# A change to a kernel

A Trainium2 kernel in Tile. Each change is traced through the code before it is run; then its result is given, and at the end why.

## The inputs

From the reference program:

~~~python
D_MODEL = 1024
BATCH = 1
SEQ = 2048
DEPTH = 1
HEAD_DIM = D_MODEL // 16
ATTN_HEADS = 6
ATTN_WIDTH = ATTN_HEADS * HEAD_DIM
ATTN_PATTERNS = ((128, 1), (512, 4), (2048, 16))
HEADS_PER_PATTERN = ATTN_HEADS // len(ATTN_PATTERNS)
CONV_GROUPS = 4
CONV_WIDTH = CONV_GROUPS * HEAD_DIM
CONV_TAPS = 31
LRU_HEADS = 6
LRU_WIDTH = LRU_HEADS * HEAD_DIM
LRU_CONV_TAPS = 4
LRU_C = 8.0
MIX_WIDTH = ATTN_WIDTH + CONV_WIDTH + LRU_WIDTH
D_FF = 4 * D_MODEL
RMS_EPS = 1e-6
LN_EPS = 1e-5
Q0 = 0
K0 = Q0 + ATTN_WIDTH
V0 = K0 + ATTN_WIDTH
CA0 = V0 + ATTN_WIDTH
CG0 = CA0 + CONV_WIDTH
LG0 = CG0 + CONV_WIDTH
LX0 = LG0 + LRU_WIDTH
IN_COLS = LX0 + LRU_WIDTH
kernel_name = "hymba_style_conv_dilattn_rglru_block"
_drawn_inputs = setup_inputs
def setup_inputs(seed: int = 0) -> dict:
    key = jax.random.key(seed)
    ks = jax.random.split(key, 20)
    n = jax.random.normal
    f32 = jnp.float32
    x = n(ks[0], (BATCH, SEQ, D_MODEL), f32)
    norm1_g = 1.0 + 0.02 * n(ks[1], (DEPTH, D_MODEL), f32)
    w_in = n(ks[2], (DEPTH, D_MODEL, IN_COLS), f32) * D_MODEL ** -0.5
    conv_dw_w = n(ks[3], (DEPTH, CONV_TAPS, CONV_WIDTH), f32) * CONV_TAPS ** -0.5
    conv_dw_b = 0.02 * n(ks[4], (DEPTH, CONV_WIDTH), f32)
    conv_ln_g = 1.0 + 0.02 * n(ks[5], (DEPTH, CONV_WIDTH), f32)
    conv_ln_b = 0.02 * n(ks[6], (DEPTH, CONV_WIDTH), f32)
    lru_conv_w = n(ks[7], (DEPTH, LRU_CONV_TAPS, LRU_WIDTH), f32) * LRU_CONV_TAPS ** -0.5
    lru_conv_b = 0.02 * n(ks[8], (DEPTH, LRU_WIDTH), f32)
    blk = LRU_WIDTH // LRU_HEADS
    lru_wa = n(ks[9], (DEPTH, LRU_HEADS, blk, blk), f32) * blk ** -0.5
    lru_ba = 0.02 * n(ks[10], (DEPTH, LRU_WIDTH), f32)
    lru_wx = n(ks[11], (DEPTH, LRU_HEADS, blk, blk), f32) * blk ** -0.5
    lru_bx = 0.02 * n(ks[12], (DEPTH, LRU_WIDTH), f32)
    a_c = jax.random.uniform(ks[13], (DEPTH, LRU_WIDTH), f32, 0.9, 0.999)
    a0 = a_c ** (1.0 / LRU_C)
    lru_lambda = jnp.log(a0) - jnp.log1p(-a0)
    w_out = n(ks[14], (DEPTH, MIX_WIDTH, D_MODEL), f32) * MIX_WIDTH ** -0.5
    norm2_g = 1.0 + 0.02 * n(ks[15], (DEPTH, D_MODEL), f32)
    w_up = n(ks[16], (DEPTH, D_MODEL, D_FF), f32) * D_MODEL ** -0.5
    w_down = n(ks[17], (DEPTH, D_FF, D_MODEL), f32) * D_FF ** -0.5
    final_g = 1.0 + 0.02 * n(ks[18], (D_MODEL,), f32)
    return {"x": x, "norm1_g": norm1_g, "w_in": w_in, "conv_dw_w": conv_dw_w, "conv_dw_b": conv_dw_b,
            "conv_ln_g": conv_ln_g, "conv_ln_b": conv_ln_b, "lru_conv_w": lru_conv_w, "lru_conv_b": lru_conv_b,
            "lru_wa": lru_wa, "lru_ba": lru_ba, "lru_wx": lru_wx, "lru_bx": lru_bx, "lru_lambda": lru_lambda,
            "w_out": w_out, "norm2_g": norm2_g, "w_up": w_up, "w_down": w_down, "final_g": final_g}
def setup_inputs(seed=0):
    import zlib
    import numpy as np
    out = dict(_drawn_inputs(seed))
    spreads = {}
    factors = {'norm1_g': 5.126,
     'conv_dw_b': 31.836,
     'conv_ln_g': 59.464,
     'conv_ln_b': 64.0,
     'lru_ba': 21.866,
     'lru_bx': 43.41,
     'norm2_g': 10.456,
     'final_g': 25.334,
     'lru_conv_b': 5.156}
    for name, (base, spread) in spreads.items():
        noise = np.random.default_rng([zlib.crc32(name.encode()), seed]).standard_normal(out[name].shape)
        drawn = base * np.exp(spread * noise) if base else spread * noise
        out[name] = __import__('jax').numpy.asarray(drawn.astype(out[name].dtype))
    for name, factor in factors.items():
        out[name] = (out[name] * factor).astype(out[name].dtype)
    return out
~~~

## The kernel

This version passes the check below. Parts that the changes do not touch are left out, as marked.

~~~python
import numpy as np
import concourse.bass as bass
import concourse.tile as tile
from concourse import mybir
F32 = mybir.dt.float32
F32R = mybir.dt.float32r
AF = mybir.ActivationFunctionType
OP = mybir.AluOpType
PSUM = bass.MemoryType.PSUM
P = 128
D = 1024
S = 2048
HS = 1024
NB = 512
KT = D // P
F = 4096
HD = 64
KH = KT // 2
TCKW = {"schedule_with_timeline_sim": False}
FT = F // P
NSET = FT // 2
MEAN = 256.0 / D
RMS_EPS = 1e-6
LN_EPS = 1e-5
TAPS = 31
LTAPS = 4
PATTERNS = ((128, 1), (512, 4), (2048, 16))
MASK = -1.0e30
LOW = -10_000_000
Q_T, K_T, V_T, CA_T, CG_T, LG_T, LX_T = 0, 3, 6, 9, 11, 13, 16
MIX_ORDER = [3, 4, 5, 6, 7, 0, 1, 2]
COLUMN_ORDER = ([11, 9, 12, 10, 0, 3, -1, 1, 4, 2, 5, 16, 13, 17, 14, 18, 15],
                [11, 9, 12, 10, 0, 3, 1, 4, 2, 5, 16, 13, 17, -1, 14, 18, 15])
VW = 3 * P
A11, A12, A22, S1, S2, S3, S4, A21 = range(8)
OUT_SHARE, UP_SHARE, DOWN_SHARE = 0.7, 1.0, 1.0
T_AT = ((2, 3), (16, 17), (8, 9), (10, 11), (12, 13), (14, 15))
S_AT = ((0, 1), (4, 5), (6, 7), (18, 19), (20, 21), (22, 23))
PRODUCTS = (1, 2, 7, 6, 4, 5, 3)
MOVING = {1: A11, 2: A12, 7: S3, 6: S2, 4: A22, 5: S1, 3: S4}
VEC = {}
# ... lines 42 to 47 left out
VEC_N = _n
CONST_N = 6 * 256 + P
# ... lines 50 to 70 left out
def body(tc, xt, w_in, w_v, w_out, w_up, w_down, vecs, lru_wa, lru_wx, consts, out):
    nc = tc.nc
    pools = {}
    def pool(name, bufs, space=None, **kw):
        if space is not None:
            kw["space"] = space
        cm = tc.tile_pool(name=name, bufs=bufs, **kw)
        pools[name] = cm
        return cm.__enter__()
    def close(*names):
        for name in names:
            pools.pop(name).__exit__(None, None, None)
# ... lines 83 to 85 left out
    pool("edge", 1, side="right").tile([P, 8], F32, name="edge")
# ... lines 87 to 89 left out
    rounded = [(xa if i < 6 else xb).tile([P, 4 * HS], F32R, name=f"rounded{i}") for i in range(7)]
# ... lines 91 to 94 left out
    def X(i):
        return rounded[i // 4][:, i % 4 * HS:(i % 4 + 1) * HS]
    def ring(tiles):
        at = [0]
        def take():
            at[0] += 1
            return tiles[(at[0] - 1) % len(tiles)]
        return take
    slot = ring([X(i) for i in range(24)])
    wide_ring = ring([X(24 + i // 2)[:, i % 2 * NB:(i % 2 + 1) * NB] for i in range(8)])
    tmp_tile = ring([fp.tile([P, NB], F32, name=f"tmp{i}") for i in range(3)])
    raw_tile = ring([fp.tile([P, NB], F32, name=f"raw{i}") for i in range(5)])
    row_tile = ring([fp.tile([P, HS], F32, name=f"row{i}") for i in range(2)])
    def z_tile():
        return zp.tile([P, HS], F32, name="z", tag="Z")
    def wide_tile():
        return wp.tile([P, HS + 32], F32, name="wide", tag="W")
    def work(h):
        return wide_tile() if h == 0 else mtile()
    def mtile():
        return mp.tile([P, 544], F32, name="m", tag="M")
    def work_pair(h):
        if h == 0:
            t = wp.tile([P, HS + 32], F32R, name="wr", tag="W")
            return t[:, :NB], t[:, NB:HS]
        return tuple(mp.tile([P, 544], F32R, name="mr", tag="M")[:, :NB] for _ in range(2))
    def main_bank():
        return pm.tile([P, NB], F32, name="mm", tag="mm")
    def mix_bank():
        return px.tile([P, NB], F32, name="mb", tag="mb")
    def conv_bank():
        return pc.tile([P, NB], F32, name="cb", tag="cb")
    def low():
        return tc.high_priority(offset=LOW)
    def first():
        return tc.high_priority()
# ... lines 131 to 135 left out
    oscr = tc.dram_tile([3, P, S], F32, name="oscr")
    sscr = tc.dram_tile([3, S, 4], F32, name="sscr")
    rscr = tc.dram_tile([S], F32, name="rscr")
    wscr = tc.dram_tile([3, 2, S], F32, name="wscr")
    mscr = tc.dram_tile([8, P, S], F32, name="mscr")
    xscr = tc.dram_tile([KT, P, S], F32, name="xscr")
    nscr = tc.dram_tile([2, HS], F32, name="nscr")
# ... lines 143 to 149 left out
    ident = cst.tile([P, P], F32, name="ident")
    ones_d = cst.tile([P, P], F32, name="ones_d")
    ones_cr = cst.tile([P, P], F32R, name="ones_cr")
    vec = cst.tile([P, VEC_N], F32, name="vec")
    nc.sync.dma_start(vec, vecs)
    nc.gpsimd.memset(ones_d, 1.0 / D)
    nc.scalar.activation(ones_cr, ones_d, AF.Copy, scale=D / 256.0)
    eps_r = cst.tile([P, 1], F32, name="eps_r")
    nc.gpsimd.memset(eps_r, RMS_EPS)
    eps_l = cst.tile([P, 1], F32, name="eps_l")
    nc.gpsimd.memset(eps_l, LN_EPS)
    rcol = [cst.tile([P, HS // P], F32, name=f"rcol{h}") for h in range(2)]
    splus = cst.tile([P, 16], F32, name="splus")
    stat = [cst.tile([P, 96], F32, name=f"stat{h}") for h in range(2)]
    ncol = [cst.tile([P, 48], F32, name=f"ncol{h}") for h in range(2)]
    def v(name, i=0, n=1):
        at = VEC[name][0] + i
        return vec[:, at:at + n]
    def setup():
        for m, w in enumerate((lru_wa, lru_wx)):
            raw = wide_tile()[:, :3 * P]
            nc.gpsimd.memset(raw, 0.0)
            for t in range(3):
                for j in range(2):
                    nc.sync.dma_start(raw[j * HD:(j + 1) * HD, t * P + j * HD:t * P + (j + 1) * HD], w[2 * t + j])
            gh, gl = X(22)[:, m * 3 * P:(m + 1) * 3 * P], X(23)[:, m * 3 * P:(m + 1) * 3 * P]
            split(raw, gh, gl)
# ... lines 177 to 179 left out
        zero = cst.tile([P, 32], F32, name="zero")
# ... lines 181 to 187 left out
        nc.scalar.activation(w[0], lam, AF.Abs)
        nc.scalar.activation(w[0], w[0], AF.Exp, scale=-1.0)
        nc.vector.tensor_scalar(w[1], w[0], 2.0, None, op0=OP.add)
        nc.vector.reciprocal(w[1], w[1])
# ... lines 192 to 201 left out
        nc.vector.tensor_scalar(w[4], w[2], -8.0, None, op0=OP.mult)
    def split(raw, h, l, scale=None):
        if scale is None:
            nc.scalar.copy(h, raw)
            nc.vector.tensor_sub(l, raw, h.bitcast(F32))
        else:
            nc.scalar.activation(h, raw, AF.Copy, scale=scale)
            nc.vector.scalar_tensor_tensor(l, raw, scale, h.bitcast(F32), op0=OP.mult, op1=OP.subtract)
    def load_w(src):
        n = src.shape[-1]
        raw = raw_tile()[:, :n]
        nc.sync.dma_start(raw, src)
        h, l = wide_ring()[:, :n], wide_ring()[:, :n]
        split(raw, h, l)
        return h, l
    def products(banks, w, n, a, first_, last_):
        wh, wl = w
        ah, al = a
        sl = slice(n * P, (n + 1) * P)
        for b, bank in enumerate(banks):
            cols = slice(b * NB, (b + 1) * NB)
            nc.tensor.matmul(bank, wh[:, sl], ah[:, cols], start=first_, stop=False)
        for b, bank in enumerate(banks):
            cols = slice(b * NB, (b + 1) * NB)
            nc.tensor.matmul(bank, wh[:, sl], al[:, cols], start=False, stop=False)
        for b, bank in enumerate(banks):
            cols = slice(b * NB, (b + 1) * NB)
            nc.tensor.matmul(bank, wl[:, sl], ah[:, cols], start=False, stop=last_)
    def sum_squares(sq, k, blk, src):
        cols = slice(blk * NB, (blk + 1) * NB)
        if k == 0:
            nc.scalar.activation(sq[:, cols], src, AF.Square)
        else:
            t = tmp_tile()
            nc.scalar.activation(t, src, AF.Square)
            nc.vector.tensor_add(sq[:, cols], sq[:, cols], t)
    def total(bank, ones, pair):
        h, l = pair
        with first():
            nc.tensor.matmul(bank, ones, h, start=True, stop=False)
            nc.tensor.matmul(bank, ones, l, start=False, stop=True)
    def quarter_mean(bank, pair):
        nc.tensor.matmul(bank, ones_cr, pair[0], start=True, stop=False)
        nc.tensor.matmul(bank, ones_cr, pair[1], start=False, stop=True)
    def groups(tiles, first_pair, last_pair):
        out_, i = [], 0
        n = len(tiles)
        if first_pair:
            out_.append(tiles[:3])
            i = 3
        stop = n - 2 if last_pair else n
        while i < stop:
            out_.append(tiles[i:i + 1])
            i += 1
        if last_pair:
            out_.append(tiles[stop:])
        return out_
    def project(src, group, acts, nk, evac, hook=None):
        banks = [[main_bank() if i < 2 else mix_bank() for _ in range(2)] for i in range(len(group))]
        w = {}
        if not len(acts):
            acts.between = lambda: w.update({0: load_w(src(group[0], 0))})
        for k in range(nk):
            while len(acts) < k + 1:
                acts.more()
            if hook is not None and k == hook[0]:
                hook[1]()
            for i, t in enumerate(group):
                if k % 4 == 0 and (k or i not in w):
                    w[i] = load_w(src(t, k // 4))
                products(banks[i], w[i], k % 4, acts[k], k == 0, k == nk - 1)
            while len(acts) < (min(k + 2, nk) if k < 4 else nk):
                acts.more()
        for i, t in enumerate(group):
            evac(t, banks[i])
    last_x = [None]
    def inproj(h, after=None):
        sq = row_tile()
        class Acts(list):
            between = None
            def more(self):
                k = len(self)
                hh, ll = slot(), slot()
                for blk in range(2):
                    cols = slice(blk * NB, (blk + 1) * NB)
                    raw = raw_tile()
                    dma = nc.sync.dma_start(raw, xt[k][:, h * HS + blk * NB:h * HS + (blk + 1) * NB])
# ... lines 289 to 293 left out
                    if self.between is not None:
                        self.between()
                        self.between = None
                self.append((hh, ll))
        acts = Acts()
        if h:
            while len(acts) < KT:
                acts.more()
        cols_ = groups(COLUMN_ORDER[h], h == 0, True)
        r1 = row_tile()
        def norm():
            for blk in range(2):
                cols = slice(blk * NB, (blk + 1) * NB)
                pair = [X((8 if h else 16) + i)[:, cols] for i in range(2)]
                split(sq[:, cols], *pair)
                bank = main_bank() if h else (mix_bank, conv_bank)[blk]()
                quarter_mean(bank, pair)
                nc.scalar.activation(r1[:, cols], bank, AF.Sqrt, bias=eps_r, scale=MEAN)
                nc.vector.reciprocal(r1[:, cols], r1[:, cols])
        gates = {}
        held = []
        tok = slice(h * HS, (h + 1) * HS)
        ptok = slice(32 + h * HS, 32 + (h + 1) * HS)
        def evac(t, banks):
            z = z_tile()
            for b, bank in enumerate(banks):
                cols = slice(b * NB, (b + 1) * NB)
                r = r1[:, cols]
                zc = z[:, cols]
                if t < CA_T:
# ... lines 324 to 333 left out
                    if t < K_T:
                        nc.vector.scalar_tensor_tensor(zc, src, HD ** -0.5, r, op0=OP.mult, op1=OP.mult)
                    else:
                        nc.vector.tensor_mul(zc, src, r)
# ... lines 338 to 353 left out
        def project_v():
# ... lines 355 to 362 left out
            for c0 in range(0, HS // P, 4):
                banks = [main_bank()[:, :VW] for _ in range(4)]
                for k in range(KT):
                    wh, wl = load_w(w_v[k])
                    ah, al = acts[k]
                    for i, bank in enumerate(banks):
                        c = slice((c0 + i) * P, (c0 + i + 1) * P)
                        nc.tensor.matmul(bank, ah[:, c], wh, start=k == 0, stop=False)
                        nc.tensor.matmul(bank, ah[:, c], wl, start=False, stop=False)
# ... lines 372 to 379 left out
        for n, grp in enumerate(cols_):
# ... lines 381 to 388 left out
            elif n == 0:
                project(src, grp, acts, KT, lambda t, b_: held.append((t, b_)))
                norm()
                for t, b_ in held:
                    evac(t, b_)
            else:
                project(src, grp, acts, KT, evac)
    def loads(h):
        return nc.gpsimd if h else nc.sync
    def stores(h):
        return nc.gpsimd if h else nc.sync
    def conv_taps(t0, n, early, tiles=(0, 1)):
        tile_, q = wide_tile if early else mtile, nc.sync if early else nc.gpsimd
        us, ys = [], []
        for t in tiles:
            us.append(tile_())
            q.dma_start(us[-1][:, :n + 30], uscr[t][:, t0 + 2:t0 + n + 32])
            ys.append(tile_()[:, :n])
        yield 0
        yield 0
        for k in range(TAPS):
            for t, u, a in zip(tiles, us, ys):
# ... lines 411 to 413 left out
                else:
                    nc.vector.scalar_tensor_tensor(a, u[:, k:k + n], w, a, op0=OP.mult, op1=OP.add)
            if len(tiles) == 2 or k % 2 == 0:
                yield 1.5
        return ys
    def conv_norm(t0, yc, early):
        tile_, q = wide_tile if early else mtile, nc.sync if early else nc.gpsimd
        s = tile_()[:, :NB]
        nc.vector.tensor_add(s, yc[0], yc[1])
# ... lines 423 to 446 left out
        for t, a in enumerate(yc):
            nc.vector.tensor_mul(a, a, s)
            nc.scalar.activation(a, a, AF.Silu, scale=v("conv_ln_g", t), bias=v("conv_ln_b", t))
        yield 1.4
        for t, a in enumerate(yc):
            q.dma_start(mscr[3 + t][:, t0:t0 + NB], a)
        yield 0
    def conv_whole(t0, n, early):
        ys = yield from conv_taps(t0, n, early)
        for c in range(0, n, NB):
            yield from conv_norm(t0 + c, [a[:, c:c + NB] for a in ys], early)
    def conv_ahead(t0):
        a, = yield from conv_taps(t0, HS, True, (0,))
        nc.sync.dma_start(cscr, a)
    def conv_rest(t0):
        for c in range(0, HS, NB):
            other = mtile()[:, :NB]
            nc.gpsimd.dma_start(other, cscr[:, c:c + NB])
            a, = yield from conv_taps(t0 + c, NB, False, (1,))
            yield from conv_norm(t0 + c, [other, a], False)
    state = cst.tile([P, 3], F32, name="state")
    def mtile_r():
        return mp.tile([P, 544], F32R, name="mr", tag="M")[:, :NB]
    def lru_mixer(h):
        n = HS if h == 0 else NB
        for t0 in range(h * HS, (h + 1) * HS, n):
            for t in range(3):
                x = work(h)
                gw = mtile_r()
                loads(h).dma_start(x[:, :n + 3], lscr[t][:, t0 + 29:t0 + n + 32])
                loads(h).dma_start(gw[:, :NB].bitcast(F32), gates_w[t])
                u = work(h)[:, :n]
                if h:
# ... lines 480 to 503 left out
                gg = work(h)[:, :n]
                loads(h).dma_start(gg, gscr[t][:, t0:t0 + n])
                a = work(h)[:, :n]
                nc.scalar.activation(a, r, AF.Exp, scale=splus[:, 12 + t:13 + t])
                nc.scalar.activation(r, r, AF.Tanh, scale=splus[:, 9 + t:10 + t])
                yield 0.7
                nc.scalar.activation(i, a, AF.Square)
# ... lines 511 to 513 left out
                nc.vector.tensor_mul(u, u, r)
                init = 0.0 if t0 == 0 else state[:, t:t + 1]
                nc.vector.tensor_tensor_scan(i, a, u, init, OP.mult, OP.add)
                if t0 + n < S:
                    nc.vector.tensor_copy(state[:, t:t + 1], i[:, n - 1:n])
                yield 2.1
                nc.vector.tensor_mul(gg, gg, i)
                yield 0.7
                stores(h).dma_start(mscr[5 + t][:, t0:t0 + n], gg)
    def attn_loads(h):
        return nc.gpsimd
    def fetch_keys(h, g, bt, half):
        load = attn_loads(h).dma_start
        c0 = h * HS + bt * NB + half * 256
        back = (P, NB, HS)[g]
        own = slice(c0, c0 + 256)
        lead = 0 if c0 < back else P if g == 0 else 256
        width = lead + 256
        raw = mtile()[:, :NB]
        for a in range(2):
            ap = slice(a * HD, (a + 1) * HD)
            load(raw[ap, :].rearrange("p (j n) -> p j n", j=2), zscr[Q_T + g][:, own].rearrange("(j p) n -> p j n", j=2))
        lows = []
        for j in range(2 if lead else 1):
            kl = mtile_r()[:, :width if lead else NB]
            lows.append(kl)
            rows = slice(j * HD, (j + 1) * HD)
            for a in range(2):
                dst = kl[a * HD:(a + 1) * HD, :].bitcast(F32)
                if g == 0 and lead:
                    load(dst, zscr[K_T + g][rows, c0 - lead:c0 + 256])
# ... lines 545 to 548 left out
                else:
                    load(dst.rearrange("p (j n) -> p j n", j=2), zscr[K_T + g][:, own].rearrange("(j p) n -> p j n", j=2))
        vv = mtile()[:, :width]
        vc = slice(g * P, (g + 1) * P)
        if g == 0:
            load(vv.rearrange("p (b c) -> p b c", c=P), vscr[c0 - lead:c0 + 256, vc].rearrange("(b p) c -> p b c", p=P))
        else:
            for at, t in ((lead, 0),) + (((0, back),) if lead else ()):
# ... lines 557 to 561 left out
                else:
# ... lines 563 to 565 left out
                    for e in range(2):
                        load(dst[e * HD:(e + 1) * HD], src[:, at_r:at_r + 2, e, :])
        return raw, lows, vv, lead
    def split_keys(raw, lows, vv, lead):
        qs = mtile_r()
        nc.scalar.copy(qs, raw)
        nc.vector.tensor_sub(qs[HD:, :], raw[HD:, :], qs[HD:, :].bitcast(F32))
        keys = []
        for kl in lows:
            kh = mtile_r()[:, :kl.shape[-1]]
            nc.scalar.copy(kh, kl.bitcast(F32))
            nc.vector.tensor_sub(kl, kl.bitcast(F32), kh.bitcast(F32))
            keys += [(kh, kl)] if lead else [(kh[:, j * 256:(j + 1) * 256], kl[:, j * 256:(j + 1) * 256]) for j in range(2)]
        return qs, keys, vv, lead
    def attention(h):
        sets = [(g, bt, half) for g in range(3) for bt in range(2) for half in range(2)]
        t0 = h * HS
        def bias_of(g):
            b = mtile()[:, :NB]
            attn_loads(h).dma_start(b, consts[:, g * NB:(g + 1) * NB])
            return b
# ... lines 587 to 593 left out
        def batch_end(g, bt, ob):
            nonlocal outs
            if g < 2:
                o = mtile()[:, :NB]
                if g == 0:
                    copies = [lambda: nc.scalar.copy(o, ob)]
                else:
                    copies = [lambda: nc.scalar.copy(o.rearrange("p (s r) -> p r s", r=4), ob.rearrange("p (r s) -> p r s", r=4))]
                saves = [lambda: stores(h).dma_start(oscr[g][:, t0 + bt * NB:t0 + (bt + 1) * NB], o)]
            else:
                if bt == 0:
                    outs = [mtile()[:, :NB] for _ in range(2)]
                oo = ob.rearrange("p (r s) -> p r s", r=8)
                copies = [lambda b=b, o=outs[b]: nc.scalar.copy(
                    o.rearrange("p (s r) -> p r s", r=16)[:, bt * 8:(bt + 1) * 8, :], oo[:, :, b * 32:(b + 1) * 32]) for b in range(2)]
                saves = [] if bt == 0 else [lambda b=b, o=outs[b]: stores(h).dma_start(
                    oscr[g][:, t0 + b * NB:t0 + (b + 1) * NB], o) for b in range(2)]
            if bt == 1:
                saves.append(lambda: store_stats(h, g))
            done.extend((copies, saves))
        def run_done():
            if done:
                for f in done.pop(0):
                    f()
        for n, (g, bt, half) in enumerate(sets):
            for uu in range(2):
                u = half * 2 + uu
                sl = slice(u * P, (u + 1) * P)
                run_done()
                if turn is not None:
# ... lines 624 to 634 left out
                s = conv_bank() if h else mix_bank()
                sb = mtile()[:, :NB]
                lo = 0 if prev else P
                for j in range(2):
                    sc = s[:, j * 256:(j + 1) * 256]
# ... lines 640 to 647 left out
                    nc.vector.tensor_tensor_reduce(
                        sb[:, j * 256 + lo:j * 256 + 256], src, bias[:, j * 256 + lo:(j + 1) * 256],
                        1.0, -3.0e38, OP.add, OP.max, top[:, j:j + 1])
                nc.vector.tensor_scalar(neg, top, -1.0, None, op0=OP.mult)
# ... lines 652 to 655 left out
                for j in range(2):
                    pj = sb[:, j * 256 + lo:j * 256 + 256]
                    nc.scalar.activation(pj, pj, AF.Exp, bias=neg[:, j:j + 1], accum_out=tot[:, j:j + 1])
                if uu == 0 and n + 1 < len(sets):
                    got = fetch_keys(h, *sets[n + 1])
                if uu and half and bt and g < 2:
                    bias = bias_of(g + 1)
                run_done()
                def turned(g=g, bt=bt, u=u, sl=sl, prev=prev, before=before, own=own, ob=ob, sb=sb, vv=vv):
                    pt = mix_bank()
                    with first():
                        for i in range(4):
                            if i % 2 or prev:
                                nc.tensor.transpose(pt[:, i * P:(i + 1) * P], sb[:, i * P:(i + 1) * P], ident)
                    ps = mtile()[:, :NB]
                    if prev:
                        nc.scalar.copy(ps, pt)
# ... lines 673 to 675 left out
                    def values():
                        for j in range(2):
                            hp = slice(j * HD, (j + 1) * HD)
                            with first():
                                if prev:
                                    c = slice(before + j * HD, before + (j + 1) * HD)
                                    nc.tensor.matmul(ob[hp, sl], vv[:, c], ps[:, j * 256:j * 256 + P], start=True, stop=False)
                                c = slice(own + j * HD, own + (j + 1) * HD)
                                nc.tensor.matmul(ob[hp, sl], vv[:, c], ps[:, j * 256 + P:j * 256 + 256], start=not prev, stop=True)
                        if u == 3:
                            batch_end(g, bt, ob)
                    return values
                turn = turned
                if uu and n + 1 < len(sets):
                    qs, keys, vv, lead = split_keys(*got)
                    yield 1.8
# ... lines 692 to 700 left out
    def store_stats(h, g):
        st = stat[h][:, 32 * g:32 * (g + 1)]
        dst = sscr[g][h * HS:(h + 1) * HS]
        if g == 0:
            stores(h).dma_start(dst.rearrange("(u p) f -> p u f", p=P), st.rearrange("p (u f) -> p u f", f=4))
        elif g == 1:
            stores(h).dma_start(dst.rearrange("(b s r) f -> s b r f", b=2, r=4), st.rearrange("p (b r f) -> p b r f", b=2, r=4))
        else:
            for e in range(2):
                stores(h).dma_start(dst.rearrange("(s u e) f -> e s u f", u=8, e=2)[e],
                                    st[e * HD:(e + 1) * HD].rearrange("p (u f) -> p u f", f=4))
    def combine(h):
        t0 = h * HS
        ml = mtile()
        both = ml[:, 128:320].rearrange("p (g w f) -> p g w f", g=3, f=4)
        m = ml[:, 0:48].rearrange("p (g w) -> p g w", g=3)
        l = ml[:, 48:96].rearrange("p (g w) -> p g w", g=3)
        top, tot = ml[:, 96:112], ml[:, 112:128]
        for j in range(2):
            for g in range(3):
                loads(h).dma_start(both[j * HD:(j + 1) * HD, g], sscr[g][t0:t0 + HS].rearrange("(c w) f -> c w f", w=16))
        yield 0
        yield 0
        yield 0
        for j in range(2):
            jp = slice(j * HD, (j + 1) * HD)
            nc.vector.tensor_copy(m[jp], both[jp, :, :, j])
            nc.vector.tensor_copy(l[jp], both[jp, :, :, 2 + j])
        def wide(a):
            return a.unsqueeze(1).to_broadcast([P, 3, 16])
        nc.vector.tensor_max(top, m[:, 0, :], m[:, 1, :])
        nc.vector.tensor_max(top, top, m[:, 2, :])
        nc.vector.tensor_tensor(m, m, wide(top), OP.subtract)
        nc.scalar.activation(m, m, AF.Exp)
        yield 1.2
        nc.vector.tensor_tensor(l, l, m, OP.mult)
        nc.vector.tensor_add(tot, l[:, 0, :], l[:, 1, :])
        nc.vector.tensor_add(tot, tot, l[:, 2, :])
        nc.vector.reciprocal(tot, tot)
        nc.vector.tensor_tensor(m, m, wide(tot), OP.mult)
        yield 1.2
        for g in range(3):
            for j in range(2):
                stores(h).dma_start(wscr[g][j, t0:t0 + HS].rearrange("(c w) -> c w", w=16), m[j * HD:(j + 1) * HD, g, :])
        yield 0
        parts = [(b, g) for b in range(2) for g in range(3)]
        held = []
        def scale():
            c, g, w, o = held.pop(0)
            nc.vector.tensor_mul(o, o, w)
            return c, g, o
        for b, g in parts:
            c = slice(t0 + b * NB, t0 + (b + 1) * NB)
            w = mtile()[:, :NB]
            for j in range(2):
                loads(h).dma_start(w[j * HD:(j + 1) * HD, :], wscr[g][j:j + 1, c].to_broadcast([HD, NB]))
            o = mtile()[:, :NB]
            loads(h).dma_start(o, oscr[g][:, c])
            held.append((c, g, w, o))
            yield 0
            yield 0
            if len(held) == 3:
                c, g, o = scale()
                yield 0.7
                stores(h).dma_start(mscr[g][:, c], o)
        while held:
            c, g, o = scale()
            yield 0.7
            stores(h).dma_start(mscr[g][:, c], o)
    def mixers(h):
        yield from attention(h)
        yield from combine(h)
        if h:
            yield from conv_rest(HS)
        else:
            yield from conv_whole(0, HS, True)
        yield from lru_mixer(h)
    aside, chores, credit = [None], [], [0.0]
    def chore():
        if chores and next(chores[0], chores) is chores:
            chores.pop(0)
    mains, seen = {}, [0]
    held_engines = (mybir.EngineType.PE, mybir.EngineType.DVE, mybir.EngineType.Activation)
    def tick(share):
        chore()
        credit[0] = min(credit[0] + share, 2.0 * share)
        if aside[0] is None or credit[0] <= 0:
            return
        traced = nc.cur_bb.bb.instructions
        for i in traced[seen[0]:]:
            mains[i.engine] = i
        at = len(traced)
        cost = next(aside[0], None)
        for i in traced[at:]:
            if i.engine in held_engines and i.engine in mains:
                tc.add_manual_dep(i, mains[i.engine].name, mybir.DependencyInfo(
                    mybir.DependencyClass.NoSync, mybir.DependencyReason.DATA), reason="step")
        seen[0] = len(traced)
        if cost is None:
            aside[0] = None
        else:
            credit[0] -= cost
    def hi(i):
        return X(i)[:, :NB]
    def lo(i):
        return X(i)[:, NB:]
    def f32(a):
        return a.bitcast(F32)
    def halves(raw, h, l):
        nc.scalar.copy(h, raw)
        nc.vector.tensor_sub(l, raw, f32(h))
    OPS = {A11: (0, 1, 8, 9), S2: (2, 24, 10, 11), S3: (3, 25, 12, 13), S1: (4, 5, 14, 15), A12: (6, 26, 16, 17),
           S4: (7, 27, 18, 19), A22: (20, 21, 22, 23)}
    ACTS = (16, 8)
    CHANNELS = (0, 4, 1, 5, 2, 6, 3, 7)
    def out_at(n):
        return 1 - n // 4 % 2, n % 4 + n // 8 * 4
    def act_load(h, m, n0, n1):
        i, t0 = ACTS[m] + n0, h * HS + m * NB
        k = MIX_ORDER[n0]
        dst = rounded[i // 4].rearrange("p (s b n) -> p s b n", s=4, b=2)[:, i % 4:i % 4 + n1 - n0, 1, :]
        nc.sync.dma_start(f32(dst), mscr[k:k + n1 - n0, :, t0:t0 + NB].rearrange("k p n -> p k n"))
    def act_split(m, n):
        i = ACTS[m] + n
        halves(f32(lo(i)), hi(i), lo(i))
    def out_pair(w, pairs):
        if w in (2, 3):
            return X(20 + 2 * w), X(21 + 2 * w)
        i = w % 4 * 2
        return pairs[i:i + 2]
    def out_load(w, pairs):
        nc.sync.dma_start(f32(out_pair(w, pairs)[1]), out_w[CHANNELS[w]])
    def out_split(w, pairs):
        wh, wl = out_pair(w, pairs)
        halves(f32(wl), wh, wl)
    def out_matmuls(n, pairs, banks, ks):
        m, w = out_at(n)
        wh, wl = out_pair(w, pairs)
        bank = banks[n % 4]
        b0 = ACTS[m]
        for k in ks:
            sl = slice(k * P, (k + 1) * P)
            nc.tensor.matmul(bank, wh[:, sl], hi(b0 + k), start=k == 0, stop=False)
            nc.tensor.matmul(bank, wh[:, sl], lo(b0 + k), start=False, stop=False)
            nc.tensor.matmul(bank, wl[:, sl], hi(b0 + k), start=False, stop=k == KT - 1)
    def out_first(pairs):
        out_load(0, pairs)
        out_load(1, pairs)
        for n0, n1 in ((0, 2), (2, 4), (4, 5), (5, 8)):
            act_load(0, 1, n0, n1)
        last_act = next(i for i in reversed(nc.cur_bb.bb.instructions) if i.engine == mybir.EngineType.Activation)
        with tc.issue_after(last_act):
            out_split(0, pairs)
            for n in range(KT):
                act_split(1, n)
    def out_second(h, pairs):
        if not h:
            out_load(2, pairs)
            out_load(3, pairs)
        for n0, n1 in ((0, 2), (2, 4), (4, 5), (5, 8)):
            act_load(h, 0, n0, n1)
    def low_tiles(h):
        lp = pool(f"low{h}", 1, side="right", reuse_waits="tile")
        wraw = lp.tile([P, 4 * NB], F32, name="wraw")
        more = [lp.tile([P, HS], F32R, name=f"pair{5 + i}") for i in range(3)]
        plain = lp.tile([P, 3 * NB], F32, name="low")
        rest = [lp.tile([P, NB], F32, name=f"low{i}") for i in range(13)]
        at = [wraw[:, i * NB:(i + 1) * NB] for i in range(4)] + [plain[:, i * NB:(i + 1) * NB] for i in range(3)] + rest
        return wraw, plain, at, more
    class Weights:
        def __init__(self, wraw, plain, at, pairs):
            self.wraw, self.plain, self.at, self.pairs = wraw, plain, at, pairs
        def load(self, f):
            at = self.at
            nc.sync.dma_start(at[2], w_up[f][:, 2 * NB:3 * NB])
            nc.sync.dma_start(at[0], w_up[f][:, 0:NB])
            nc.sync.dma_start(at[4 + f % 2 * 2], w_up[f][:, NB:2 * NB])
        def sums(self, f):
            at, b22 = self.at, self.at[4 + f % 2 * 2]
            nc.vector.tensor_sub(at[3], at[2], at[0])
            nc.vector.tensor_sub(at[2], b22, at[2])
            nc.vector.tensor_sub(at[1], b22, at[3])
        def first(self):
            halves(self.wraw[:, :HS], self.pairs[0], self.pairs[1])
        def second(self):
            halves(self.wraw[:, HS:], self.pairs[2], self.pairs[3])
        def load_plain(self, f):
            nc.sync.dma_start(self.at[5], w_up[f][:, 3 * NB:])
        def before_fourth(self):
            nc.vector.tensor_sub(self.at[7], self.at[5], self.at[1])
        def plain_(self, f):
            halves(self.plain[:, f % 2 * NB:f % 2 * NB + HS], self.pairs[4], self.pairs[5])
        def fourth(self):
            halves(self.at[7], self.pairs[6][:, :NB], self.pairs[6][:, NB:])
        def of(self, i, f):
            if i == 4:
                return self.pairs[6][:, :NB], self.pairs[6][:, NB:]
            n, c = {1: (0, 0), 6: (0, 1), 7: (2, 0), 5: (2, 1)}.get(i, (4, (i + f + 1) % 2))
            return [self.pairs[n + j][:, c * NB:(c + 1) * NB] for j in range(2)]
    def sp_order():
        queued, mark = [], [len(nc.cur_bb.bb.instructions)]
        def in_order():
            for i in nc.cur_bb.bb.instructions[mark[0]:]:
                if i.engine == mybir.EngineType.SP:
                    if queued:
                        tc.add_manual_dep(i, queued[-1].name, mybir.DependencyInfo(
                            mybir.DependencyClass.NoSync, mybir.DependencyReason.DATA), reason="queue")
                    queued.append(i)
            mark[0] = len(nc.cur_bb.bb.instructions)
        return in_order
    def outproj(h, wts, banks, begun):
        at, pairs = wts.at, wts.pairs
        e_at = [mtile()[:, :NB] for _ in range(4)] if h else at[16:19]
        es = len(e_at)
        sq, sqt = (at[12], at[14]), at[19]
        names = (A21, A22, S1, A11, A12)
        tiles = [dict(zip(names, [at[i] for i in where])) for where in (
            (0, 1, 2, 3, 4), (5, 6, 7, 13, 15), (11, 5, 9, 7, 13), (10, 8, 3, 15, 17))]
        def where(n):
            m, w = out_at(n)
            return m, CHANNELS[w], slice(h * HS + m * NB, h * HS + (m + 1) * NB)
        def residual(n):
            m, d, tok = where(n)
            nc.sync.dma_start(e_at[n % es], xt[d][:, tok])
        def evac(n):
# ... lines 926 to 928 left out
            g = t[{(1, 0): A21, (1, 1): A22, (0, 0): A11, (0, 1): A12}[m, d // 4]]
            nc.scalar.activation(g, e, AF.Copy, scale=v("norm2_g", d))
            nc.sync.dma_start(xscr[d][:, tok], e)
            if d == 0:
# ... lines 933 to 988 left out
        for k in range(4):
            nc.sync.dma_start(f32(lo(OPS[A22][k])), ascr[k])
        return sq, tiles
    def split_op(op, k, src):
        halves(src, hi(OPS[op][k]), lo(OPS[op][k]))
    def up(h, wts, banks, rest, prologue):
        sq, tiles = rest
# ... lines 996 to 998 left out
        OF = {1: A11, 2: A12, 3: S4, 4: A22, 5: S1, 6: S2, 7: S3}
        def product(i, f, bank, fresh):
            wh, wl = wts.of(i, f)
            for k in range(KH):
                x = OPS[OF[i]][k]
                sl = slice(k * P, (k + 1) * P)
                kw = {} if fresh else {"skip_group_check": True}
                nc.tensor.matmul(bank, wh[:, sl], hi(x), start=fresh and k == 0, stop=False, **kw)
                nc.tensor.matmul(bank, wh[:, sl], lo(x), start=False, stop=False, **kw)
                nc.tensor.matmul(bank, wl[:, sl], hi(x), start=False, stop=k == KH - 1, **kw)
        def put(q, f, t):
            nc.sync.dma_start(fscr[h, q, f], t)
        def squared(t, src):
            with first():
                nc.scalar.activation(t, src, AF.Relu)
            nc.scalar.activation(t, t, AF.Square)
        def start_of(stage):
# ... lines 1016 to 1023 left out
            if stage in (3, 4):
                for k in (2 * stage - 6, 2 * stage - 5):
                    x = OPS[A22][k]
                    split_op(A22, k, f32(lo(x)))
            elif stage == 5:
                wts.fourth()
        done, sums = None, []
        for f in range(NSET + 1):
            last = f == NSET - 1
            def extra(stage):
                if not f:
                    start_of(stage)
                elif last:
                    prologue(stage)
# ... lines 1038 to 1081 left out
            elif not f:
                means = [(mtile_r(), mtile_r()) for m in range(2)]
                for m in range(2):
                    halves(sq[m], *means[m])
            extra(2)
            tick(UP_SHARE)
# ... lines 1088 to 1096 left out
            if not f:
                for m in range(2):
                    bank = conv_bank()
                    quarter_mean(bank, means[m])
                    nc.scalar.activation(sq[m], bank, AF.Identity, bias=eps_r, scale=MEAN)
                    nc.scalar.dma_start(nscr[h:h + 1, m * NB:(m + 1) * NB], sq[m][0:1, :])
            elif not last:
# ... lines 1104 to 1130 left out
    def down_steps(h):
        kept, second = [], []
        def t_tiles(t):
            return [X(i) for i in T_AT[t % 6]]
        def s_tiles(g):
            return [X(i) for i in S_AT[g % 6]]
        def two(a):
            return a.rearrange("p (k n) -> p k n", k=2)
        def s_load(g):
            n, kp = divmod(g, 8)
            nc.sync.dma_start(two(f32(s_tiles(g)[1])),
                              fscr[h, MOVING[PRODUCTS[n]], 2 * kp:2 * kp + 2].rearrange("k p n -> p k n"))
        def s_split(g):
            sh, sl = s_tiles(g)
            halves(f32(sl), sh, sl)
        def t_load(t):
            n, kp = divmod(t, 8)
            i = PRODUCTS[n]
            def block(dst, a, b):
                rows = slice(16 * a + 2 * kp, 16 * a + 2 * kp + 2)
                nc.sync.dma_start(two(dst), w_down[rows, :, b * NB:(b + 1) * NB].rearrange("k p n -> p k n"))
            if i == 1:
                nc.sync.dma_start(two(f32(t_tiles(t)[1])), down_w[2 * kp:2 * kp + 2].rearrange("k p n -> p k n"))
            if i in (2, 7, 5):
                block(kept[kp], *{2: (1, 0), 7: (1, 1), 5: (0, 1)}[i])
            if i in (7, 6, 4, 5, 3):
                block(second[t % 3], *{7: (0, 1), 6: (0, 0), 4: (1, 0), 5: (0, 0), 3: (1, 1)}[i])
        def t_sum(t):
            n, kp = divmod(t, 8)
            i = PRODUCTS[n]
            if i in (7, 5):
                nc.vector.tensor_sub(kept[kp], kept[kp], second[t % 3])
            elif i == 6:
                nc.vector.tensor_add(kept[kp], kept[kp], second[t % 3])
            elif i == 4:
                nc.vector.tensor_sub(kept[kp], second[t % 3], kept[kp])
        def t_split(t):
            n, kp = divmod(t, 8)
            th, tl = t_tiles(t)
            halves(f32(tl) if n == 0 else second[t % 3] if PRODUCTS[n] == 3 else kept[kp], th, tl)
        return s_load, s_split, s_tiles, t_load, t_sum, t_split, t_tiles, kept, second
    def down_prologue(steps):
# ... lines 1173 to 1197 left out
    def down(h, steps, banks, hooks):
        s_load, s_split, s_tiles, t_load, t_sum, t_split, t_tiles, kept, second = steps
        lp = pool(f"early{h}", 1, reuse_waits="tile")
        kept.extend(lp.tile([P, HS], F32, name=f"kept{i}") for i in range(8))
        u = lp.tile([P, 4 * NB], F32, name="u")
        rp = pool(f"late{h}", 1, side="right", reuse_waits="tile")
        z0, z1 = (rp.tile([P, 4 * NB], F32, name=f"z{i}") for i in range(2))
        mrow = rp.tile([P, HS], F32, name="mrow")
        sq = {m: rp.tile([P, NB], F32, name=f"sum{m}") for m in (1, 0)}
        tmps = [rp.tile([P, NB], F32, name=f"square{i}") for i in range(2)]
        vv = rp.tile([P, 4 * NB], F32, name="v")
        sp = pool(f"second{h}", 1, side="right", reuse_waits="tile")
        second.extend(sp.tile([P, HS], F32, name=f"second{i}") for i in range(3))
        def part(t, j):
            return t[:, j * NB:(j + 1) * NB]
        def tok(m):
            return slice(h * HS + m * NB, h * HS + (m + 1) * NB)
        def three(t):
            return t.rearrange("p (j n) -> p j n", j=4)
        def res_load(z, m, dh):
            nc.sync.dma_start(three(z), xscr[4 * dh:4 * dh + 4, :, tok(m)].rearrange("j p n -> p j n"))
        def res_scale(z, m):
            nc.vector.tensor_mul(three(z), three(z), mrow[:, m * NB:(m + 1) * NB].unsqueeze(1).to_broadcast([P, 4, NB]))
        def squares(m, z, fresh):
            for j in range(4):
                if fresh and j == 0:
                    nc.scalar.activation(sq[m], part(z, j), AF.Square)
                else:
                    t = tmps[j % 2]
                    nc.scalar.activation(t, part(z, j), AF.Square)
                    nc.vector.tensor_add(sq[m], sq[m], t)
                if j % 2:
                    yield
        def finish_rest(m, zs, load):
            r = sq[m]
            nc.scalar.activation(tmps[0], mrow[:, m * NB:(m + 1) * NB], AF.Square, scale=(RMS_EPS * D / P) ** 0.5)
            nc.vector.tensor_add(r, r, tmps[0])
            for j in range(4):
# ... lines 1236 to 1240 left out
            pair = mtile_r(), mtile_r()
            halves(r, *pair)
            yield
            bank = conv_bank()
# ... lines 1245 to 1247 left out
            yield
            nc.scalar.activation(r, bank, AF.Sqrt, scale=MEAN)
            yield
            nc.vector.reciprocal(r, r)
            yield
            yield from scaled(m, zs)
        def finish(m, zs, load=None):
# ... lines 1255 to 1265 left out
            nc.scalar.activation(q, part(zs[-1], 3), AF.Square)
            nc.scalar.activation(t, mrow[:, m * NB:(m + 1) * NB], AF.Square, scale=RMS_EPS ** 0.5)
            yield
            bank = conv_bank()
# ... lines 1270 to 1280 left out
        def scaled(m, zs):
            r = sq[m]
            for dh in (1, 0):
                for j in range(4):
                    d = 4 * dh + j
                    y = part(zs[dh], j)
                    nc.vector.scalar_tensor_tensor(y, y, v("final_g", d), r, op0=OP.mult, op1=OP.mult)
                    if j % 2:
                        yield
                        for q in (j - 1, j):
                            (nc.sync if h and not m else nc.gpsimd).dma_start(out[4 * dh + q][:, tok(m)], part(zs[dh], q))
        upto = {"s load": 4, "s split": 2, "load": 6, "sum": 6, "split": 4}
        def ahead(g):
            for name, to, do in (("s load", 6, s_load), ("s split", 3, s_split), ("sum", 4, t_sum), ("split", 3, t_split), ("load", 6, t_load)):
                while upto[name] < min(g + to, 56):
                    do(upto[name])
                    upto[name] += 1
        def matmuls(g, j, kk):
            n, kp = divmod(g, 8)
            (sh, sl), (th, tl) = s_tiles(g), t_tiles(g)
            fresh = PRODUCTS[n] not in (2, 3)
            x = slice(kk * NB, (kk + 1) * NB)
            c = slice(kk * NB + j * P, kk * NB + (j + 1) * P)
            k0, k1 = kp + kk == 0, kp * 2 + kk == 15
            kw = {} if fresh else {"skip_group_check": True}
            nc.tensor.matmul(banks[j], th[:, c], sh[:, x], start=fresh and k0, stop=False, **kw)
            nc.tensor.matmul(banks[j], th[:, c], sl[:, x], start=False, stop=False, **kw)
            nc.tensor.matmul(banks[j], tl[:, c], sh[:, x], start=False, stop=k1, **kw)
        def evac(i, j):
            if i == 1:
                nc.scalar.copy(part(u, j), banks[j])
            elif i == 7:
                nc.scalar.copy(part(vv, j), banks[j])
            elif i == 6:
                nc.vector.tensor_add(part(u, j), part(u, j), banks[j])
            else:
                z = {2: z0, 4: z1, 5: z0, 3: vv}[i]
                nc.vector.tensor_add(part(z, j), part(z, j), banks[j])
        def aside_of(n, kp):
            i = PRODUCTS[n]
            if i == 2:
                if kp == 0:
                    nc.sync.dma_start(mrow, nscr[h:h + 1, :].to_broadcast([P, HS]))
                    res_load(z0, 0, 0)
                elif kp == 3:
# ... lines 1326 to 1347 left out
        for g in range(56):
# ... lines 1349 to 1363 left out
            if kp == 7:
                if i == 6:
                    nc.vector.tensor_add(vv, vv, u)
                elif i == 2:
                    chores.append(squares(0, z0, True))
                    nc.scalar.dma_start(yscr[:, :, tok(0)].rearrange("j p n -> p j n"), three(z0))
                elif i == 4:
                    chores.append(squares(1, z1, True))
                elif i == 5:
                    chores.append(finish(1, (z1, z0)))
            in_order()
        def again():
            nc.gpsimd.dma_start(three(z1), yscr[:, :, tok(0)].rearrange("j p n -> p j n"))
        return finish(0, (z1, vv), again)
    def run(gen):
        for _ in gen:
            pass
# ... lines 1381 to 1388 left out
    def left_pairs(h):
        bp = pool(f"pairs{h}", 1, reuse_waits="tile")
        return [bp.tile([P, HS], F32R, name=f"pair{i}") for i in range(5)]
    pairs = []
    def between(n):
        if n == 4:
            with tc.high_priority(offset=-1000):
                run(conv_ahead(HS))
        elif n == len(COLUMN_ORDER[1]) - 2:
            close("wide")
            pairs.extend(left_pairs(0))
            out_first(pairs)
# ... lines 1401 to 1403 left out
    next(aside[0])
    seen[0] = len(nc.cur_bb.bb.instructions)
    main = pool("banks", 1, PSUM, reuse_waits="tile")
    banks = [main.tile([P, NB], F32, name=f"bank{i}") for i in range(4)]
    begun = 0
    for h in range(2):
# ... lines 1410 to 1417 left out
        def hooks(kp):
            if kp == 0:
                while aside[0] is not None:
                    tick(1e9)
            elif h == 0 and kp == 1:
                close("early0")
                nb = pool("xb1", 1, reuse_waits="tile")
                rounded[6] = nb.tile([P, 4 * HS], F32R, name="rounded7")
# ... lines 1426 to 1428 left out
            elif h == 0:
                for n0, n1 in ((), ((0, 2),), ((2, 4),), ((4, 5), (5, 6)), ((6, 8),), ())[kp - 2]:
                    act_load(1, 1, n0, n1)
                if kp in (3, 5, 6):
                    out_load({3: 1, 5: 2, 6: 3}[kp], state_["pairs"])
# ... lines 1434 to 1461 left out
_LAUNCH = (("xt", (KT, P, S)), ("w_in", (16, P, KT * P)), ("w_v", (KT, P, VW)), ("w_out", (KT, P, KT * P)), ("w_up", (NSET, P, 4 * NB)),
           ("w_down", (FT, P, D)), ("vecs", (P, VEC_N)), ("lru_wa", (6, HD, HD)), ("lru_wx", (6, HD, HD)),
           ("consts", (P, CONST_N)))
def kernel(**inputs):
# ... lines 1466 to 1468 left out
    def lhs(w, m):
        return w.reshape(KT, P, m, P).transpose(2, 1, 0, 3).reshape(m, P, KT * P)
    def chan(x):
        return x.reshape(-1, x.shape[-1] // P, P).transpose(2, 1, 0).reshape(P, -1)
# ... lines 1473 to 1486 left out
    args = [nc.dram_tensor(f"in_{n}", shape, F32, kind="ExternalInput").ap() for n, shape in _LAUNCH]
    out = nc.dram_tensor("out", (KT, P, S), F32, kind="ExternalOutput").ap()
# ... lines 1489 to 1494 left out
~~~

## The check

Each version is built for the chip and then run in the instruction-level simulator with its race detector on. The run must end, and the outputs must be finite and agree with the reference within bounds. A version can fail by a data race, a semaphore race, a deadlock, NaN or inf, wrong values, a read of memory that it has not written, or a refusal by the build. The simulator fills memory that was never written with NaN and refuses most reads of bytes that still belong to an earlier tile. Tile gives a tile its slot at its first write; tiles of one tag take their slots in the order in which the code first writes them, while other ready work may be reordered; a deadlock over slots is found when the kernel is built.

## Change 1, to the kernel above

~~~diff
--- before.py
+++ after.py
@@ -743,30 +743,6 @@
             for j in range(2):
                 stores(h).dma_start(wscr[g][j, t0:t0 + HS].rearrange("(c w) -> c w", w=16), m[j * HD:(j + 1) * HD, g, :])
         yield 0
-        parts = [(b, g) for b in range(2) for g in range(3)]
-        held = []
-        def scale():
-            c, g, w, o = held.pop(0)
-            nc.vector.tensor_mul(o, o, w)
-            return c, g, o
-        for b, g in parts:
-            c = slice(t0 + b * NB, t0 + (b + 1) * NB)
-            w = mtile()[:, :NB]
-            for j in range(2):
-                loads(h).dma_start(w[j * HD:(j + 1) * HD, :], wscr[g][j:j + 1, c].to_broadcast([HD, NB]))
-            o = mtile()[:, :NB]
-            loads(h).dma_start(o, oscr[g][:, c])
-            held.append((c, g, w, o))
-            yield 0
-            yield 0
-            if len(held) == 3:
-                c, g, o = scale()
-                yield 0.7
-                stores(h).dma_start(mscr[g][:, c], o)
-        while held:
-            c, g, o = scale()
-            yield 0.7
-            stores(h).dma_start(mscr[g][:, c], o)
     def mixers(h):
         yield from attention(h)
         yield from combine(h)
@@ -815,14 +791,28 @@
     CHANNELS = (0, 4, 1, 5, 2, 6, 3, 7)
     def out_at(n):
         return 1 - n // 4 % 2, n % 4 + n // 8 * 4
+    shares = {}
     def act_load(h, m, n0, n1):
         i, t0 = ACTS[m] + n0, h * HS + m * NB
         k = MIX_ORDER[n0]
+        if k < 3:
+            for n in range(n0, n1):
+                g = MIX_ORDER[n]
+                nc.sync.dma_start(f32(lo(ACTS[m] + n)), oscr[g][:, t0:t0 + NB])
+                w = shares[m, n] = mtile()[:, :NB]
+                for j in range(2):
+                    nc.sync.dma_start(w[j * HD:(j + 1) * HD, :], wscr[g][j:j + 1, t0:t0 + NB].to_broadcast([HD, NB]))
+            return
         dst = rounded[i // 4].rearrange("p (s b n) -> p s b n", s=4, b=2)[:, i % 4:i % 4 + n1 - n0, 1, :]
         nc.sync.dma_start(f32(dst), mscr[k:k + n1 - n0, :, t0:t0 + NB].rearrange("k p n -> p k n"))
     def act_split(m, n):
         i = ACTS[m] + n
-        halves(f32(lo(i)), hi(i), lo(i))
+        x = f32(lo(i))
+        if (m, n) in shares:
+            w = shares.pop((m, n))
+            nc.vector.tensor_mul(w, w, x)
+            x = w
+        halves(x, hi(i), lo(i))
     def out_pair(w, pairs):
         if w in (2, 3):
             return X(20 + 2 * w), X(21 + 2 * w)
~~~

### Trace

**Step 1. The hunks.**
- Hunk 1 deletes the tail of `combine`: six `w`/`o` pairs from tag "M", the loads from `wscr` and `oscr`, the `tensor_mul`, the stores to `mscr[0..2]`, and the yields between them.
- Hunk 2 adds the dict `shares`. For `k < 3`, `act_load` now loads `oscr[g]` into `lo(i)` and the weights into a new "M" tile, all on `nc.sync`. `act_split` multiplies the two before `halves`. PSUM is untouched.

**Step 2. Which calls take the new branch?** `MIX_ORDER = [3, 4, 5, 6, 7, 0, 1, 2]`.
- In `out_first` and `out_second` the ranges are (0,2), (2,4), (4,5), (5,8), so k = 3, 5, 7, 0. Only the last is below 3, and n = 5, 6, 7 gives g = 0, 1, 2.
- In the hooks, (4,5) gives 7, (5,6) gives 0 and (6,8) gives 1. The range (6,8) covers g = 1, 2.
- Every printed range with k below 3 takes the new branch, so none reads the now unwritten `mscr[0..2]` through the old path.

**Step 3. Are addresses and layout the same?**
- The old destination was index `b=1` of `"p (s b n)"` with s = `i % 4`. That is columns 512 to 1023 of X(i), which is `lo(i) = X(i)[:, NB:]`.
- For m = 1, n = 5..7, i is 21, 22, 23. For m = 0 it is 13, 14, 15.
- The source columns `t0:t0+NB` with `t0 = h*HS + m*NB` match the deleted `c` for b = m.
- Rows 0..63 take `wscr[g][0]` and rows 64..127 take `wscr[g][1]`, as deleted. Widths are 512 everywhere, and an "M" tile holds 544.

**Step 4. Arithmetic and legality.**
- `nc.vector.tensor_mul(w, w, x)` has two SBUF fp32 inputs, both starting at partition 0. The Trainium skill's VectorE hang clause concerns two SBUF inputs starting in different quadrants, so it does not arise.
- The output coincides exactly with one input, so there is no shifted overlap.
- `halves(x, hi(i), lo(i))` then copies w to `hi` and writes `w - hi` to `lo`. The raw value in `lo` is overwritten only after the multiply has read it, and both accesses are traced on that tile.
- The fp32 product is what used to pass through `mscr`, so the values are equal.

**Step 5. Who writes `oscr` and `wscr` before the first read?**
- `batch_end` writes `oscr`, and `combine` writes `wscr` in the loop that stays just above the deletion.
- For h = 0, `out_first` also reads `mscr[5..7]`, the last product of `mixers(0)`, in calls before (5,8). The code needed that whole generator traced by then, and `combine` precedes `lru_mixer` inside it. The line that drains the generator is left out. Removed yields can only shorten it.
- For h = 1, `while aside[0] is not None: tick(1e9)` at kp 0 drains `mixers(1)` before the hook loads at kp 5 and 6.
- Both scratches are `tc.dram_tile`s, so the gpsimd or sync stores are followed by tracked waits. Queue order is not relied upon. Later attention writes for h = 1 touch columns 1024 and up, away from h = 0 reads.

**Step 6. Does every share meet its split?**
- `out_first` loads (1, 5..7) and at once runs `act_split(1, n)` for all eight n, so the dict empties.
- Splits for m = 0, and for m = 1 in h = 1, lie in omitted lines (outproj or hooks). Whether they call `act_split` cannot be read there, but it is the printed function for that task and takes m as an argument.
- Keys omit h. The h = 1 load of (1, 5) comes in `down(0)`, after the h = 0 entry was popped in `out_first`.

**Step 7. Can the "M" ring deadlock?** The number of buffers is left out.
- New live tiles are three per m, so at most six when both m of h = 1 are loaded.
- `attention` alone keeps raw, two lows, vv, the split qs and two keys, bias, two outs, sb and ps in play, plus prefetched keys. This suggests a ring of a dozen or so, though the printed code does not state it.
- For h = 1 the aside is drained before the w tiles are written. What comes beside them is a pair in `finish_rest` for each m and four `e_at` tiles: 6 + 4 + 4 = 14 at the extreme, were all alive together.

**Step 8. Does releasing a w need anything behind it in the ring?**
- A w tile is freed after one multiply, one copy and one subtract. These need the `oscr` load, the `wscr` loads and the old readers of X(i) gone. None takes a further "M" tile.
- In `outproj(0)`, ticks may trace attention tiles before the m = 0 splits. The manual deps run from aside instructions to mains (`add_manual_dep(i, mains[...])`), so a split does not wait on attention. If attention lacks a slot, the splits can go ahead and free three.
- For h = 1, X(13..15) are freed by the last matmuls of `down(0)`, and those take operands from X and the `kept`/`second` tiles. That chain has no "M" tile.
- This closes the cycle on the printed lines. The omitted parts of `finish` remain unseen.

**Step 9. SP and ACT order.**
- In `out_first`, `issue_after(last_act)` puts ACT copies behind an earlier ACT instruction. The new multiply is on VectorE and gets no such edge, and the copy waits for it by data.
- Where `sp_order` chains SP, the w loads wait for a slot and hold up later SP loads. Those tiles ahead of them in the ring that come from `mixers` with h = 1 do not need later SP transfers, since its loads and stores use gpsimd.
- For h = 0, sync stores such as `mscr[5 + t]` are traced earlier.

**Step 10. What the deletion leaves.** `combine` ends on `yield 0`, and `mixers` continues with `conv_whole` or `conv_rest`. No removed local (`parts`, `held`, `scale`) is used later in `combine`. `mtile` is still used in `outproj`, and `mtile_r`, on the same pool, in `finish_rest`, so the pool is open when `act_load` calls it.

**Step 11. Weighing.** Addresses, values, operand rules and writer order all close. The riskiest new access is the w tile loaded in the hooks and held until its split. It is closed by `while aside[0] is not None: tick(1e9)`, which empties the aside first, and by a release chain without "M" tiles. The remaining doubt is a deadlock over slots through the unseen ring size, and, less likely, an omitted split that bypasses `act_split`. The forecast is a pass.

Verdict before the run: it passes the check (chance of passing: 77 in 100).

### Result

The version passed the check.

## Why change 1 passed

A near version produced NaN or inf:

~~~text
NonfiniteError: mscr_117 has 131072 nan elements, 100%
~~~

From that version to this one:

~~~diff
--- before.py
+++ after.py
@@ -796,8 +796,9 @@
         i, t0 = ACTS[m] + n0, h * HS + m * NB
         k = MIX_ORDER[n0]
-        if k == 0:
-            for g in range(3):
-                nc.sync.dma_start(f32(lo(i + g)), oscr[g][:, t0:t0 + NB])
-                w = shares[m, n0 + g] = mtile()[:, :NB]
+        if k < 3:
+            for n in range(n0, n1):
+                g = MIX_ORDER[n]
+                nc.sync.dma_start(f32(lo(ACTS[m] + n)), oscr[g][:, t0:t0 + NB])
+                w = shares[m, n] = mtile()[:, :NB]
                 for j in range(2):
                     nc.sync.dma_start(w[j * HD:(j + 1) * HD, :], wscr[g][j:j + 1, t0:t0 + NB].to_broadcast([HD, NB]))
~~~

The risk lies in how calls are routed to the two paths of `act_load`. Change 1 deletes the only printed stores to `mscr[0]`, `mscr[1]` and `mscr[2]`, so no call may read those through the old path.

With `MIX_ORDER = [3, 4, 5, 6, 7, 0, 1, 2]`, the hooks split the tail into `(5, 6)` and `(6, 8)`, whose first entries are k = 0 and k = 1. `if k < 3:` catches both, and `for n in range(n0, n1)` loads exactly the shares of that call.

The near version tested `if k == 0:`. There `(6, 8)` gave k = 1 and fell through to `mscr[k:k + n1 - n0, :, t0:t0 + NB]`, that is `mscr[1:3]`, never written. The message fits in size: 2 × 128 × 512 = 131072 elements, all NaN. It names `mscr_117` but not the reading call; that call is likely the hook's `(6, 8)`, since `(5, 8)` has k = 0 and was caught.

The rule comes from the check: memory never written is NaN. In the kernel before the change, `stores(h).dma_start(mscr[g][:, c], o)` in `combine` wrote those rows.

On a chip. No chip run of this version is shown, and a pass in the simulator leaves that open.

The trace in hindsight. The forecast was right. Step 2 decided it: it ran every printed range, saw that `(6,8)` starts at k = 1, and concluded that none reads the unwritten `mscr[0..2]`. Step 5 supplied the writers of `oscr` and `wscr`.

Step 3 is false in "For m = 1, n = 5..7, i is 21, 22, 23. For m = 0 it is 13, 14, 15." `ACTS = (16, 8)` gives 13, 14, 15 for m = 1 and 21, 22, 23 for m = 0; the `lo(i)` match holds for both. Step 8 is also false in "those take operands from X and the `kept`/`second` tiles": in `matmuls` the operands come from `s_tiles` and `t_tiles`, which are X tiles alone, and `kept` and `second` only feed the splits that fill them. Its point that no "M" tile is in that chain stands on the printed lines.

Step 7's ring of "a dozen or so" was a guess, and step 6's splits and step 5's drain before `out_first` rested on left-out lines. The pass settles the doubts over a slot deadlock and a bypassed `act_split` for this build.

To carry over. When a change removes the stores to some rows of a buffer and reroutes their readers by a test on the first index of a range, run every caller's range through that test, including callers that split the range differently.
